# A change to a kernel

A Trainium2 kernel in Tile for eight cores. Each change is traced through the code before it is run; then its result is given, and at the end why.

## The inputs

From the reference program:

~~~python
D_MODEL = 1024
BATCH = 1
SEQ = 256
DEPTH = 2
HEAD_DIM = 64
MOBA_HEADS = 8
DSA_HEADS = 8
MOBA_BLOCK = 256
MOBA_TOPK = 3
MOBA_QCHUNK = 32
DSA_TOPK = 256
DSA_QBLOCK = 128
IDX_HEADS = 4
IDX_DIM = 64
REL_BUCKETS = 32
REL_MAX_DIST = 1024
MLA_HEADS = 16
MLA_Q_RANK = 384
MLA_KV_RANK = 256
MLA_NOPE = 64
MLA_ROPE = 32
MLA_V = 64
MLA_QK = MLA_NOPE + MLA_ROPE
MLA_QBLOCK = 128
ROPE_BASE = 10000.0
D_FF_DENSE = 2816
N_EXPERTS = 8
TOP_K = 2
D_FF_EXPERT = 3584
EPS = 1e-6
EVEN_IN_SIZES = [MOBA_HEADS * HEAD_DIM] * 3 + [DSA_HEADS * HEAD_DIM] * 3 + [IDX_HEADS * IDX_DIM, IDX_DIM, IDX_HEADS]
D_IN_EVEN = sum(EVEN_IN_SIZES)
ODD_IN_SIZES = [MLA_Q_RANK, MLA_KV_RANK, MLA_ROPE]
D_IN_ODD = sum(ODD_IN_SIZES)
kernel_name = "hybrid_moba_dsa_mla_moe"
_drawn_inputs = setup_float32
def setup_float32(seed: int = 0) -> dict:
    key = jax.random.key(0)
    ks = iter(jax.random.split(key, 40))
    f32 = jnp.float32
    def w(shape, fan_in):
        return jax.random.normal(next(ks), shape, f32) * (fan_in ** -0.5)
    def gain(shape):
        return 1.0 + 0.1 * jax.random.normal(next(ks), shape, f32)
    NE = (DEPTH + 1) // 2
    NO = DEPTH // 2
    return {
        "x": jax.random.normal(next(ks), (BATCH, SEQ, D_MODEL), f32),
        "rel_bias": 0.5 * jax.random.normal(next(ks), (REL_BUCKETS, MOBA_HEADS + DSA_HEADS), f32),
        "mix_norm_e": gain((NE, D_MODEL)),
        "w_in_e": w((NE, D_MODEL, D_IN_EVEN), D_MODEL),
        "moba_q_norm": gain((NE, HEAD_DIM)),
        "moba_k_norm": gain((NE, HEAD_DIM)),
        "dsa_q_norm": gain((NE, HEAD_DIM)),
        "dsa_k_norm": gain((NE, HEAD_DIM)),
        "w_out_e": w((NE, (MOBA_HEADS + DSA_HEADS) * HEAD_DIM, D_MODEL), (MOBA_HEADS + DSA_HEADS) * HEAD_DIM),
        "ffn_norm_e": gain((NE, D_MODEL)),
        "w_gate_e": w((NE, D_MODEL, D_FF_DENSE), D_MODEL),
        "w_up_e": w((NE, D_MODEL, D_FF_DENSE), D_MODEL),
        "w_down_e": w((NE, D_FF_DENSE, D_MODEL), D_FF_DENSE),
        "mix_norm_o": gain((NO, D_MODEL)),
        "w_in_o": w((NO, D_MODEL, D_IN_ODD), D_MODEL),
        "q_a_norm": gain((NO, MLA_Q_RANK)),
        "kv_a_norm": gain((NO, MLA_KV_RANK)),
        "w_uq": w((NO, MLA_Q_RANK, MLA_HEADS * MLA_QK), MLA_Q_RANK),
        "w_ukv": w((NO, MLA_KV_RANK, MLA_HEADS * (MLA_NOPE + MLA_V)), MLA_KV_RANK),
        "mla_q_norm": gain((NO, MLA_QK)),
        "mla_k_norm": gain((NO, MLA_QK)),
        "w_out_o": w((NO, MLA_HEADS * MLA_V, D_MODEL), MLA_HEADS * MLA_V),
        "ffn_norm_o": gain((NO, D_MODEL)),
        "w_router": w((NO, D_MODEL, N_EXPERTS), D_MODEL),
        "b_router": 0.01 * jax.random.normal(next(ks), (NO, N_EXPERTS), f32),
        "w_gate_o": w((NO, N_EXPERTS, D_MODEL, D_FF_EXPERT), D_MODEL),
        "w_up_o": w((NO, N_EXPERTS, D_MODEL, D_FF_EXPERT), D_MODEL),
        "w_down_o": w((NO, N_EXPERTS, D_FF_EXPERT, D_MODEL), D_FF_EXPERT),
    }
def setup_float32(seed=0):
    import zlib
    import numpy as np
    out = dict(_drawn_inputs(seed))
    spreads = {}
    factors = {}
    for name, (base, spread) in spreads.items():
        noise = np.random.default_rng([zlib.crc32(name.encode()), seed]).standard_normal(out[name].shape)
        drawn = base * np.exp(spread * noise) if base else spread * noise
        out[name] = __import__('jax').numpy.asarray(drawn.astype(out[name].dtype))
    for name, factor in factors.items():
        out[name] = (out[name] * factor).astype(out[name].dtype)
    return out
def setup_inputs():
    return {k: jnp.asarray(v).astype(jnp.bfloat16) for k, v in setup_float32(0).items()}
~~~

## The kernel

This version passes the check below. Parts that the changes do not touch are left out, as marked.

~~~python
import math
import ml_dtypes
import numpy as np
import concourse.bass as bass
import concourse.tile as tile
from concourse import mybir
BF = mybir.dt.bfloat16
F32 = mybir.dt.float32
AF = mybir.ActivationFunctionType
ALU = mybir.AluOpType
AX = mybir.AxisListType
EPS = 1e-6
NEG = -30000.0
# ... lines 14 to 31 left out
def _consts():
    i = np.arange(128)
    ident = np.eye(128)
    anti = np.eye(128)[::-1]
    tri = (i[:, None] < i[None, :]).astype(float)
    ones = np.ones((128, 128))
# ... lines 38 to 41 left out
    sel2 = np.zeros((128, 2, 32))
    sel2[i, 0, 2 * (i % 16)] = 1
    sel2[i, 1, 2 * (i % 16) + 1] = 1
    cb = np.concatenate([ident, anti, tri, ones, causal, bd, sel2.reshape(128, 64)], 1).astype(ml_dtypes.bfloat16)
    tok = (np.arange(2)[:, None, None] * 128 + np.arange(16)[None, :, None] + np.arange(8)[None, None, :] * 16).reshape(32, 8)
    ct = np.where(np.arange(256)[None, None, :] > tok[:, :, None], -1e30, 0.0).reshape(32, 2048).astype(ml_dtypes.bfloat16)
    iota1 = np.tile(np.arange(1, 257)[None], (128, 1))
    freqs = np.float32(10000.0) ** (-np.arange(16, dtype=np.float32) / 16)
    pos = np.arange(256, dtype=np.float32)
    ang = (pos[:, None] * freqs).astype(np.float32)
    c, s = np.cos(ang), np.sin(ang)
    cs = np.concatenate([np.ones((64, 256)), c.T, c.T, -s.T, s.T], 0)
    dup = np.zeros((128, 64))
    k32 = np.arange(32)
    for a in (64, 96):
# ... lines 57 to 63 stand in the diff
    oh[32] = np.where(d < 0, NEG, 0.0)
    return cb, cf, oh.astype(ml_dtypes.bfloat16), ct
def kernel(tc, ins, outs):
    nc = tc.nc
    V, S, G, T, SY = nc.vector, nc.scalar, nc.gpsimd, nc.tensor, nc.sync
# ... lines 69 to 75 left out
    with (
        tc.tile_pool(name="big", bufs=18) as big,
        tc.tile_pool(name="keep", bufs=1) as keep,
        tc.tile_pool(name="psum", bufs=8, space=bass.MemoryType.PSUM) as psp,
    ):
        wk0_cm = tc.tile_pool(name="wa", bufs=1)
# ... lines 82 to 84 left out
        pid_v = V.partition_id()
        pid_g = G.partition_id()
        def W(name):
            return big.tile([128, 4096], BF, tag="w", name=name)
        def P1(name, dt=F32):
            return psp.tile([128, 512 if dt == F32 else 1024], dt, tag="b", name=name)
        def mm(o, l, r, first, last):
            return T.matmul(o, l, r, start=first, stop=last)
        a1 = W("a1")
        x_sb = a1[:, 0:2048].rearrange("p (t d) -> p t d", t=2)
        hTh = a1[:, 2048:4096].rearrange("p (k t) -> p k t", k=8)
        a2 = W("a2")
        hTl = a2[:, 0:2048].rearrange("p (k t) -> p k t", k=8)
        a3 = W("a3")
        V.memset(a2[:, 0:1], 0.0)
        V.memset(a3[:, 0:1], 0.0)
        x_src = ins["x"][0]
        cb = keep.tile([128, 832], BF, name="cb")
        S.dma_start(out=cb[:], in_=cb_d[:])
        for t in range(2):
            SY.dma_start(out=x_sb[:, t, :], in_=x_src[t * 128:(t + 1) * 128, :])
        rb = wk0.tile([33, 2], BF, name="rb")
# ... lines 107 to 113 stand in the diff
        S.dma_start(out=grow0[:], in_=ins["mix_norm_e"][0].rearrange("(k p) -> k p", p=128))
        S.dma_start(out=oh[:], in_=oh_d[:])
        grow1 = wk0.tile([2, 128], BF, name="grow1")
        for i, (a, b) in enumerate((("moba_q_norm", "dsa_q_norm"), ("moba_k_norm", "dsa_k_norm"))):
            G.dma_start(out=grow1[i:i + 1, 0:64], in_=ins[a][0:1, :])
            G.dma_start(out=grow1[i:i + 1, 64:128], in_=ins[b][0:1, :])
        G.dma_start(out=cf[:], in_=cf_d[:])
        ident, anti, tri, ones, causal, bd64 = (cb[:, i * 128:(i + 1) * 128] for i in range(6))
        sel2 = cb[:, 768:832].rearrange("p (j c) -> p j c", j=2)
        identf = cf[:, 0:128]
        iota1 = cf[:, 128:384]
# ... lines 125 to 130 stand in the diff
        for g in range(2):
            SY.dma_start(out=rb[0:32, g:g + 1], in_=rb_src[:, g, bass.ds(pid, 1)])
        SY.dma_start(out=wi, in_=w_in[:, :, 3072:3396])
        wa_t = W("wa")
        wa = wa_t[:, 0:8 * 384].rearrange("p (k c) -> p k c", k=8)
        w_heads = w_in[:, :, 0:3072].rearrange("p k (g t h d) -> p k g t h d", g=2, t=3, h=8)
        for t in range(3):
            for g in range(2):
                SY.dma_start(
                    out=wa[:, :, t * 128 + g * 64:t * 128 + g * 64 + 64],
                    in_=w_in[:, :, bass.ds(pid * 64 + (g * 1536 + t * 512), 64)],
                )
        ctab = wk0.tile([32, 256], BF, name="ctab")
        SY.dma_start(out=ctab[:], in_=ct_d[:, bass.ds(pid * 256, 256)])
        r0 = 0
        gcol = {}
        for nm, n in (("ffn_norm_e", 8), ("mix_norm_o", 8), ("ffn_norm_o", 8), ("q_a_norm", 3), ("kv_a_norm", 2)):
# ... lines 148 to 151 left out
        SY.dma_start(out=xo[:], in_=x_src[bass.ds(pid * 32, 32), :])
        for i, nm in enumerate(("mla_q_norm", "mla_k_norm")):
            row = grow[r0 + i:r0 + 1 + i, :]
            G.dma_start(out=row[:, 0:96], in_=ins[nm][0:1, :])
            G.dma_start(out=row[:, 96:112], in_=ins[nm][0:1, 80:96])
            G.dma_start(out=row[:, 112:128], in_=ins[nm][0:1, 64:80])
        mq_c, mk_c = r0, r0 + 1
        wr = keep.tile([128, 8, 8], BF, name="wr")
        G.dma_start(out=wr[:], in_=ins["w_router"][0].rearrange("(k p) e -> p k e", p=128))
        br = keep.tile([32, 8], BF, name="br")
        G.dma_start(out=br[:], in_=ins["b_router"][0:1, :].broadcast_to([32, 8]))
        def after(dma, name):
            tc.add_manual_dep(dma.ins, name, mybir.DependencyInfo(mybir.DependencyClass.Sync, mybir.DependencyReason.DATA), reason="weight window")
        wg_src = ins["w_gate_o"][0, 0].rearrange("(k p) f -> p k f", p=128)
        wu_src = ins["w_up_o"][0, 0].rearrange("(k p) f -> p k f", p=128)
# ... lines 167 to 192 stand in the diff
        oT_all = keep.tile([128, 8, 32], BF, name="oT_all", tag="oTa")
        h1_all = keep.tile([128, 8, 256], BF, name="h1_all", tag="s4a")
# ... lines 195 to 201 stand in the diff
        G.memset(wk5[:, :, 32:64], 0.0)
        wuqx = keep.tile([128, 3, 2, 128], BF, name="wuqx")
        gq96 = keep.tile([128, 1], F32, name="gq96")
        caus2 = keep.tile([128, 128], BF, name="caus2")
        xoT = keep.tile([128, 8, 32], F32, name="xoT", tag="rA")
        def exchange(o, i, kind, pattern, stream, **sizes):
            kw = {kind: pattern}
            if sizes:
                kw["sizes"] = sizes
            if kind == "reduce":
                kw["op"] = ALU.add
            tcx = tc.collective(
                replica_groups=GROUPS, shared_outs=[o], shared_ins=[i] if kind == "reduce" else [], sems=1, stream=stream)
            with tcx as cc:
                (recv,) = cc.sems
                inc = cc.remote_dma_broadcast_einops(o, i, remote_sem=recv, **kw)
                cc.wait_inc(recv, inc, acquire=[o], acquire_for_writing=[i] if kind == "reduce" else [])
        if True:
# ... lines 220 to 232 left out
            epst = keep.tile([128, 1], F32, name="epst")
# ... lines 234 to 254 left out
            ho = wk.tile([128, 2, 8, 32], BF, name="ho")
# ... lines 256 to 263 left out
            for t in range(2):
                S.activation(dg[:, t, 0, :], ident, AF.Copy, scale=rsx[:, t:t + 1])
                V.scalar_tensor_tensor(dg[:, t, 1, :], ident, rsx[:, t:t + 1], dg[:, t, 0, :], ALU.mult, ALU.subtract)
            prs = P1("prs")
            for t in range(2):
                for hl in range(2):
                    mm(prs[0:64, t * 128:(t + 1) * 128], ones[:, 0:64], dg[:, t, hl, :], hl == 0, hl == 1)
            rsrow = wi_t[0:64, 3072:3584].bitcast(F32)
            S.activation(rsrow, prs[0:64, 0:256], AF.Copy)
            pik = P1("pik")
            for hl, hT in ((0, hTh), (1, hTl)):
                for k in range(8):
                    mm(pik[0:64, 0:256], wi[:, k, 256:320], hT[:, k, :], hl == 0 and k == 0, hl == 1 and k == 7)
            piq = P1("piq")
            piqv = piq[0:64, 0:256].rearrange("p (h a t) -> p h a t", h=4, a=2)
            for h in range(4):
# ... lines 280 to 289 stand in the diff
            V.tensor_tensor(ikh[:], pik[0:64, 0:256], rsrow, ALU.mult)
            V.tensor_tensor(ikf, pik[0:64, 0:256], rsrow, ALU.mult)
            V.tensor_tensor(ikl[:], ikf, ikh[:], ALU.subtract)
            iqa = wk.tile([64, 4, 32], F32, name="iqa")
            S.activation(iqa[:], piqv[:, :, 0, :], AF.Copy)
            iqf = wk.tile([64, 4, 32], F32, name="iqf")
            iqh = wk.tile([64, 128], BF, name="iqh")
            iql = wk.tile([64, 128], BF, name="iql")
            iqhv = iqh[:].rearrange("p (h t) -> p h t", h=4)
            V.tensor_tensor(iqhv, piqv[:, :, 1, :], iqa[:], ALU.add)
# ... lines 300 to 318 stand in the diff
            for r8 in range(8):
                V.max(out=m8[:], in_=src_)
                V.match_replace(out=sc[r8 % 2][:], in_to_replace=m8[:], in_values=src_, imm_value=-3e38)
                src_ = sc[r8 % 2][:]
            mown = wk.tile([32, 256], BF, name="mown")
            mask_i = V.tensor_scalar(mown[:], src_, -2e38, NEG, ALU.is_ge, ALU.mult)
            tc.keep_in_program_order(mask_i)
            maskb = wk.tile([128, 2, 256], BF, name="maskb")
            exchange(maskb[:], mown[:], "repeat", "R (j u) f -> S (R u) j f", "xm", j=2)
            def load_rows(src, name, n):
                t = W(name)
# ... lines 330 to 332 left out
            src_a = ins["w_out_e"][0, 0:512, :].rearrange("(k p) c -> p k c", p=64)
            src_b = ins["w_out_e"][0, 512:1024, :].rearrange("(k p) c -> p k c", p=64)
            for i in range(2):
                t, v = load_rows(ins["w_out_e"], f"woe{i}", 4)
                SY.dma_start(out=v[0:64], in_=src_a[:, i * 4:(i + 1) * 4, :])
                SY.dma_start(out=v[64:128], in_=src_b[:, i * 4:(i + 1) * 4, :])
                woe += [v[:, k, :] for k in range(4)]
            wge_t, wge = load_rows(ins["w_gate_e"], "wge", 8)
            SY.dma_start(out=wge, in_=ins["w_gate_e"][0].rearrange("(k p) c -> p k c", p=128))
# ... lines 342 to 349 stand in the diff
                t, v = load_rows(ins["w_in_o"], f"wio{i}", 4)
                after(SY.dma_start(out=v, in_=src[:, i * 4:(i + 1) * 4, :]), mask_i.ins.name)
                wio.extend(v[:, k, :] for k in range(4))
                wiov.append(v)
            wuu_t = W("wuu")
# ... lines 355 to 357 left out
            T.transpose(pg1[:, 0:2], grow1[:], ident[0:2, 0:2])
            gT1 = wk.tile([128, 2], F32, name="gT1")
            S.activation(gT1[:], pg1[:, 0:2], AF.Copy)
# ... lines 361 to 363 left out
            G.tensor_scalar(vee[:], ssx[:], EPS / 1024, EPS * EPS, ALU.mult, ALU.add)
            for t in range(2):
                G.tensor_scalar(dg[:, t, 2, :], ident, vee[:, t:t + 1], None, ALU.mult)
            pqk = P1("pqk")
            pqkv = pqk[:].rearrange("p (m t) -> p m t", m=2)
# ... lines 369 to 375 stand in the diff
            for m in range(2):
                mm(pms[:, m * 256:(m + 1) * 256], bd64, sqk[:, m * 256:(m + 1) * 256], True, False)
                for t in range(2):
                    mm(pms[:, m * 256 + t * 128:m * 256 + (t + 1) * 128], ones, dg[:, t, 2, :], False, t == 1)
            lnq = wk.tile([128, 512], F32, name="lnq")
            S.activation(lnq[:], pms[:], AF.Ln)
            rsq = lnq
            S.activation(rsq[:], lnq[:], AF.Exp, scale=-0.5)
            qkn = wa_t[:, 3104:3616].rearrange("p (m t) -> p m t", m=2)
            rsqv = rsq[:].rearrange("p (m t) -> p m t", m=2)
            for m, g_ in ((0, gq8[:]), (1, gT1[:, 1:2])):
                tc.keep_in_program_order(V.scalar_tensor_tensor(qkn[:, m, :], pqkv[:, m, :], g_, rsqv[:, m, :], ALU.mult, ALU.mult))
            pv = P1("pv")
            pvv = pv[:, 0:256].rearrange("p (t c) -> p t c", t=2)
# ... lines 390 to 397 left out
            T.transpose(pg[:, 0:64], grow[:], ident[0:64, 0:64])
            gT = keep.tile([128, 64], F32, name="gT")
            S.activation(gT[:], pg[:, 0:64], AF.Copy)
            pxo = P1("pxo", BF)
            for k in range(8):
                T.transpose(pxo[:, k * 32:(k + 1) * 32], xo[:, k * 128:(k + 1) * 128], ident[0:32, 0:32])
            S.activation(xoT[:], pxo[:, 0:256].rearrange("p (k t) -> p k t", k=8), AF.Copy)
            woo = []
            src_o = ins["w_out_o"][0].rearrange("(k p) c -> p k c", p=128)
            wo_v = [load_rows(ins["w_out_o"], f"woo{i}", 4)[1] for i in range(2)]
            for v in wo_v:
                woo.extend(v[:, k, :] for k in range(4))
            def load_woo(rows, g_i):
# ... lines 411 to 417 stand in the diff
                sm = pool.tile([128, 2, 2], F32, name=f"sm{tag}")
                rc = pool.tile([128, 2, 2], F32, name=f"rc{tag}")
                pbs = [pool.tile([128, 384], BF, name=f"pb{tag}{hi}") for hi in range(2)]
                dgr = pool.tile([128, 2, 2, 128], BF, name=f"dgr{tag}")
# ... lines 422 to 432 stand in the diff
                        if rq is not None:
                            r1 = rq[:, hi * 2 + t:hi * 2 + t + 1]
                            V.tensor_tensor(nmx[:, hi, t:t + 1], nmx[:, hi, t:t + 1], r1, ALU.mult)
                        kw = {} if rq is None else {"scale": r1}
                        cs_ = slice(t * 128, t * 128 + 128 * (t + 1))
                        S.activation(pbs[hi][:, cs_], segs[hi][t], AF.Exp, bias=nmx[:, hi, t:t + 1], accum_out=sm[:, hi, t:t + 1], **kw)
                for t in range(2):
                    for hi in range(2):
                        V.reciprocal(rc[:, hi, t:t + 1], sm[:, hi, t:t + 1])
# ... lines 442 to 448 stand in the diff
                    pts.append(ptp)
                for hi, (q, k, extra, vf) in enumerate(heads):
                    pt = pool.tile([128, 384], BF, name=f"ptb{tag}{hi}")
                    if hi == 0:
                        S.activation(pt[:], pts[hi][:, 0:384], AF.Copy)
                    else:
                        V.tensor_copy(out=pt[:], in_=pts[hi][:, 0:384])
# ... lines 456 to 466 stand in the diff
                            load_woo(((0, 0, 4), (1, 0, 1)), i_)
            def ex_m(t):
                return [(anti, hank[:, 0, 128 - t * 128:256], 0)]
            def ex_d(t):
                return [(anti, hank[:, 1, 128 - t * 128:256], 0), (ident, maskb[:, t, 0:128 * (t + 1)], 0)]
            attention(wk, [
# ... lines 473 to 475 left out
            exchange(oT_all[:], pl_dst[:].rearrange("p (s f) -> p s f", s=8), "rearrange", "R p S f -> S p R f", "x0")
# ... lines 477 to 507 left out
        with tc.tile_pool(name="wb", bufs=1) as wk:
# ... lines 509 to 517 left out
            i_ = V.tensor_tensor(h1[:], xg[:], rsb, ALU.mult)
# ... lines 519 to 538 left out
            for mp in range(4):
                pya = [P1(f"py{mp}{a}") for a in range(2)]
                for a in range(2):
                    m = mp * 2 + a
                    for f in range(3):
                        fs = 128 if f < 2 else 96
                        mm(pya[a][:, 0:256], wde[0:fs, f, m * 128:(m + 1) * 128], act[0:fs, f, :], f == 0, f == 2)
                for a in range(2):
                    m = mp * 2 + a
                    src = pya[a][:, 0:256].rearrange("p (s t) -> p s t", s=8)
                    if a == 0:
                        S.activation(ysb[:, :, m, :], src, AF.Copy)
                    else:
                        i_ = V.tensor_copy(out=ysb[:, :, m, :], in_=src)
# ... lines 553 to 559 stand in the diff
            for i in range(13):
                mm(pz_[:, 0:256], ones, ysb[:, 7].rearrange("p m t -> p (m t)"), True, True)
        with tc.tile_pool(name="wc", bufs=1) as wk:
            x2 = keep.tile([128, 8, 32], F32, name="x2", tag="rA")
            px2 = P1("px2")
            for r in range(8):
                mm(px2[:, 0:256], ident, xr[:, r, :], r == 0, r == 7)
            V.tensor_tensor(x2[:], x1[:], px2[:, 0:256].rearrange("p (k t) -> p k t", k=8), ALU.add)
            g0 = gcol["mix_norm_o"]
            h2 = wk.tile([128, 8, 32], BF, name="h2")
            V.tensor_tensor(h2[:], x2[:], gT[:, g0:g0 + 8].unsqueeze(2).broadcast_to([128, 8, 32]), ALU.mult)
# ... lines 571 to 604 left out
            V.tensor_tensor(cg_[:], pcv[:, 0:5, :], gT[:, g0:g0 + 5].unsqueeze(2).broadcast_to([128, 5, 32]), ALU.mult)
            lnc = wk.tile([128, 2, 32], F32, name="lnc")
            rsc = wk.tile([128, 2, 32], F32, name="rsc")
            for i, n_ in ((0, 384.0), (1, 256.0)):
                V.scalar_tensor_tensor(lnc[:, i, :], pcs[:, i * 32:i * 32 + 32], 1.0 / n_, vep[:], ALU.mult, ALU.add)
            S.activation(lnc[:], lnc[:], AF.Ln)
            S.activation(rsc[:], lnc[:], AF.Exp, scale=-0.5)
            V.tensor_tensor(c_my[:, 0:3, :], cg_[:, 0:3, :], rsc[:, 0:1, :].broadcast_to([128, 3, 32]), ALU.mult)
            i_ = V.tensor_tensor(c_my[:, 3:5, :], cg_[:, 3:5, :], rsc[:, 1:2, :].broadcast_to([128, 2, 32]), ALU.mult)
            load_chunks(3, i_)
            exchange(c_all.rearrange("p m (r t) -> p m r t", r=8), c_my[:], "repeat", "R p m t -> S p m R t", "x3")
# ... lines 616 to 621 stand in the diff
            rk = wk.tile([128, 2, 256], F32, name="rk")
            kt = wk.tile([128, 2, 256], BF, name="kt")
            pk, psk = [], []
            order = tc.keep_in_program_order
            V.tensor_tensor(sqp[:], c_all[0:32, 5, :], c_all[0:32, 5, :], ALU.mult)
            for h in range(2):
                pk.append(P1(f"pk{h}"))
                for k in range(2):
                    order(mm(pk[h][0:64, 0:256], wukv[:, k, h * 128:h * 128 + 64], c_all[:, 3 + k, :], k == 0, k == 1))
                order(S.activation(sqk[:, h, :], pk[h][0:64, 0:256], AF.Square))
            pq = P1("pq")
            for h in range(2):
                for k in range(3):
                    order(mm(pq[:, h * 256:(h + 1) * 256], wuqx[:, k, h, :], c_all[:, k, :], k == 0, k == 2))
                if h == 0:
                    for g in range(2):
                        psk.append(P1(f"psk{g}"))
                        order(mm(psk[g][:, 0:256], ones[0:32, :], sqp[:], True, False))
                        order(mm(psk[g][:, 0:256], ones[0:64, :], sqk[:, g, :], False, True))
            zq = wk.tile([128, 2, 256], BF, name="zq")
            V.scalar_tensor_tensor(zq[:], pq[:, 0:512].rearrange("p (h t) -> p h t", h=2), gq96[:],
                                   csT.unsqueeze(1).broadcast_to([128, 2, 256]), ALU.mult, ALU.mult)
            for h in range(2):
                order(S.activation(rk[:, h, :], psk[h][:, 0:256], AF.Ln, bias=epst[:], scale=1.0 / 96))
            for h in range(2):
                order(S.activation(rk[:, h, :], rk[:, h, :], AF.Exp, scale=-0.5))
# ... lines 648 to 674 stand in the diff
        if True:
            xe_t = wk.tile([128, 4096], BF, name="xe")
            G.memset(xe_t[:, 2048:4096], 0.0)
# ... lines 678 to 682 left out
            gb = gT[:, g0:g0 + 8].unsqueeze(2).broadcast_to([128, 8, 32])
# ... lines 684 to 695 left out
            pht = [P1(f"pht{i}", BF) for i in range(2)]
            for k in range(8):
                mm(plg[0:32, 0:8], xgh[:, k, :], wr[:, k, :], k == 0, False)
            for i in range(2):
                for k in range(4):
                    tc.keep_in_program_order(T.transpose(pht[i][0:32, k * 128:(k + 1) * 128], xgh[:, i * 4 + k, :], ident))
                if i == 0:
                    for k in range(8):
                        tc.keep_in_program_order(mm(plg[0:32, 0:8], xgl[:, k, :], wr[:, k, :], False, k == 7))
            hmy = wk.tile([32, 1024], BF, name="hmy")
            ln3 = wk.tile([32, 1], F32, name="ln3")
            rs3 = wk.tile([32, 1], F32, name="rs3")
            S.activation(ln3[:], pss3[0:32, 0:1], AF.Ln, bias=epst[0:32], scale=1.0 / 1024)
            S.activation(rs3[:], ln3[:], AF.Exp, scale=-0.5)
            lm = wk.tile([32, 16], F32, name="lm")
# ... lines 711 to 737 stand in the diff
                mm(pz3[:, 0:256], ones, xgl[:].rearrange("p k t -> p (k t)"), True, True)
            pgus = [P1(f"mgu{i}") for i in range(3)]
            for pgu in pgus:
                mm(pgu[:], zero[:], cb[:, 0:512], True, True)
        if True:
            silu_i = S.preload_act_table(AF.Silu)
            after(silu_i, em_i.ins.name)
            tc.keep_in_program_order(silu_i)
# ... lines 746 to 752 stand in the diff
            cnt = wk.tile([128, 1], mybir.dt.int32, name="cnt")
            V.tensor_scalar(cnt[:], pcn[:, 0:1], 1.0, None, ALU.max)
            pps = P1("pps")
            mm(pps[:, 0:1], tri, mk[:, 0:1], True, True)
            mm(pps[:, 1:2], tri, mk[:, 1:2], True, False)
# ... lines 758 to 764 stand in the diff
            xe = xe_t[:, 0:2048].rearrange("p (k s) -> p k s", k=8)
            yT = xe_t[:, 2048:4096].rearrange("p (m s) -> p m s", m=8)
            ac = wk.tile([128, 28, 256], BF, name="ac")
            ys = [wk.tile([128, 2, 256], BF, name=f"ys{i}") for i in range(2)]
            pieces = ((0, 4), (4, 2), (6, 1), (7, 1))
            part = [keep.tile([128, 2, n_ * 128], BF, name=f"part{i}", tag=("s4a", "s4b", "hmy2", "hmy3")[i]) for i, (u0, n_) in enumerate(pieces)]
            for j in range(2):
                V.tensor_scalar(pm[:, j, :], iota1, posm[:, j:j + 1], None, ALU.is_equal)
            rcv = [xch[:, u0 * 256:(u0 + n_) * 256].rearrange("p (j d) -> p j d", j=2) for u0, n_ in pieces]
            fin = xch[:, 2048:2304]
            fall = keep.tile([128, 2, 1024], BF, name="fall", tag="s4h")
            def reduce_in(i):
                exchange(rcv[i].rearrange("p j d -> p (j d)"), part[i][:].rearrange("p j d -> p (j d)"),
                         "rearrange", "R (S u) f -> S (R u) f", f"x6{i}", u=16)
            def send_out(i):
                u0, n_ = pieces[i]
                q0, q1 = u0 // 2, (u0 + n_ + 1) // 2
                w_ = min(n_, 2) * 128
# ... lines 783 to 787 left out
                r = slice(q0 * 32, q1 * 32)
                V.tensor_tensor(fin[r, c0:c0 + w_], pr[r, 0:w_], x3tm[r, c0:c0 + w_], ALU.add)
                for q in range(q0, q1):
                    c = slice(q * 256 + c0, q * 256 + c0 + w_)
                    exchange(fall[:, :, c], fin[q * 32:(q + 1) * 32, c0:c0 + w_], "repeat", "R (u j) d -> S (R u) j d", f"x7{u0}{q}", j=2)
# ... lines 793 to 816 stand in the diff
                regs = {}
                for e in (T, S, V):
                    r1, r4 = e.shape_register(0), e.shape_register(1)
# ... lines 820 to 823 left out
                for f in range(28):
                    c, fi = f // 4, f % 4
                    pgu = pgus[f % 3]
                    for w_, lst in ((0, mg), (1, mu)):
                        for k in range(8):
                            mm(dyn(T, pgu[:, w_ * 256:(w_ + 1) * 256]), lst[c][:, k, fi * 128:(fi + 1) * 128], dyn(T, xe[:, k, :]), k == 0, k == 7)
# ... lines 830 to 832 left out
                    if f == 8:
                        p3 = P1("p3")
# ... lines 835 to 844 stand in the diff
                                T.transpose(ppt[:, c_ * 256 + j * 128:c_ * 256 + (j + 1) * 128], pmg[:, j, c_ * 128:(c_ + 1) * 128], ident)
                        V.tensor_copy(out=pgt[:], in_=ppt[:, 0:512].rearrange("p (c t) -> p c t", c=2))
                groups = ((0, 2), (2, 2), (4, 2), (6, 1), (7, 1))
                pys = {}
                def down(u, mid=(), f0=0, f1=28):
                    if f0 == 0:
                        pys[u] = P1(f"mpy{u}")
                    py = pys[u]
                    for f in range(f0, f1):
                        if f == f0 + (f1 - f0) // 2:
                            for fn, a in mid:
                                fn(a)
                        mm(dyn(T, py[:, 0:256]), md[(u // 2) * 2 + f // 14][:, f % 14, (u % 2) * 128:(u % 2) * 128 + 128], dyn(T, ac[:, f, :]), f == 0, f == 27)
                    if f1 == 28:
                        V.tensor_copy(out=dyn(V, yT[:, u, :]), in_=dyn(V, py[:, 0:256]))
                def turn(g):
                    u0, n_ = groups[g]
                    pt_ = P1(f"pyt{g}", BF)
                    for c_ in range(2):
                        for m in range(n_):
                            T.transpose(pt_[:, (c_ * n_ + m) * 128:(c_ * n_ + m + 1) * 128], yT[:, u0 + m, c_ * 128:(c_ + 1) * 128], ident)
                    S.activation(ys[g % 2][:, :, 0:n_ * 128], pt_[:, 0:n_ * 256].rearrange("p (c d) -> p c d", c=2), AF.Copy)
                def scatter(g):
                    u0, n_ = groups[g]
                    pp = P1(f"pp{g}")
                    for j in range(2):
                        for c_ in range(2):
                            mm(pp[:, j * n_ * 128:(j + 1) * n_ * 128], pgt[:, c_, j * 128:(j + 1) * 128], ys[g % 2][:, c_, 0:n_ * 128], c_ == 0, c_ == 1)
                    pi = [i for i, (p0, _) in enumerate(pieces) if p0 <= u0][-1]
                    d0 = (u0 - pieces[pi][0]) * 128
                    S.activation(part[pi][:, :, d0:d0 + n_ * 128], pp[:, 0:n_ * 256].rearrange("p (j d) -> p j d", j=2), AF.Copy)
                    if u0 + n_ == sum(pieces[pi]):
                        reduce_in(pi)
                down(0)
                down(1)
                down(2, [(turn, 0)])
                down(3, [(scatter, 0)])
                down(4, [(turn, 1)])
# ... lines 883 to 891 stand in the diff
                send_out(1)
                send_out(2)
                send_out(3)
        wd_cm.__exit__(None, None, None)
~~~

## The check

Each version is built for the chip and then run in the instruction-level simulator with its race detector on. The run must end, and the outputs must be finite and agree with the reference within bounds. A version can fail by a data race, a semaphore race, a deadlock, NaN or inf, wrong values, a read of memory that it has not written, or a refusal by the build. The simulator fills memory that was never written with NaN and refuses most reads of bytes that still belong to an earlier tile. Tile gives a tile its slot at its first write; tiles of one tag take their slots in the order in which the code first writes them, while other ready work may be reordered; a deadlock over slots is found when the kernel is built.

## Change 1, to the kernel above

~~~diff
--- before.py
+++ after.py
@@ -57,7 +57,8 @@
         for b in (0, 32):
             dup[a + k32, b + k32] = 1
     sel = np.tile(np.eye(32), (4, 1))
-    cf = np.concatenate([ident, iota1, cs, dup, sel], 1).astype(np.float32)
+    hmask = (i[:, None] // 32 == np.arange(4)[None]).astype(float)
+    cf = np.concatenate([ident, iota1, cs, dup, sel, hmask], 1).astype(np.float32)
     d = 255 - np.arange(384)
     oh = np.zeros((33, 384))
     oh[_bucket(d), np.arange(384)] = (d >= 0).astype(float)
@@ -107,7 +108,7 @@
         rb_src = ins["rel_bias"].rearrange("b (g h) -> b g h", g=2)
         oh = wk0.tile([33, 384], BF, name="oh")
         V.memset(rb[:], 1.0)
-        cf = keep.tile([128, 736], F32, name="cf")
+        cf = keep.tile([128, 740], F32, name="cf")
         grow = wk0.tile([64, 128], BF, name="grow")
         V.memset(grow[:], 0.0)
         grow0 = wk0.tile([8, 128], BF, name="grow0")
@@ -125,6 +126,7 @@
         csT = cf[:, 384:640]
         dup = cf[:, 640:704]
         sel4 = cf[:, 704:736]
+        hmask = cf[:, 736:740]
         wi_t = W("wi")
         wi = wi_t[:, 0:2592].rearrange("p (k c) -> p k c", k=8)
         w_in = ins["w_in_e"][0].rearrange("(k p) c -> p k c", p=128)
@@ -167,26 +169,29 @@
         wd_src = ins["w_down_o"][0, 0].rearrange("(q p) d -> p q d", p=128)
         mg, mu, md = [], [], []
         chunks = [(l, n_, c) for c in range(7) for l, n_ in ((mg, "mg"), (mu, "mu"))] + [(md, "md", c) for c in range(8)]
-        half_done = []
+        partial = []
         def load_chunks(n, gate):
-            left = int(2 * n)
-            while left and (chunks or half_done):
-                if half_done:
-                    lo, hi, (lst, nm, c), t = 1, 2, *half_done.pop()
+            left = int(4 * n)
+            while left and (chunks or partial):
+                if partial:
+                    lo, (lst, nm, c), t = partial.pop()
                 else:
                     lst, nm, c = chunks.pop(0)
-                    lo, hi, t = 0, min(left, 2), W(f"{nm}{c}")
-                    if hi == 1:
-                        half_done.append(((lst, nm, c), t))
+                    lo, t = 0, W(f"{nm}{c}")
+                hi = min(4, lo + left)
+                if nm == "md" and c == 7 and lo == 0:
+                    hi = 2
+                if hi < 4:
+                    partial.append((hi, (lst, nm, c), t))
                 left -= hi - lo
                 if nm == "md":
                     v = t[:, 0:3584].rearrange("p (q d) -> p q d", q=14)
                     src_ = wd_src[:, (c % 2) * 14:(c % 2) * 14 + 14, (c // 2) * 256:(c // 2) * 256 + 256]
-                    r = slice(lo * 7, hi * 7)
+                    r = slice(lo * 7 // 2, hi * 7 // 2)
                 else:
                     v = t[:].rearrange("p (k f) -> p k f", k=8)
                     src_ = (wg_src if nm == "mg" else wu_src)[:, :, c * 512:(c + 1) * 512]
-                    r = slice(lo * 4, hi * 4)
+                    r = slice(lo * 2, hi * 2)
                 after(SY.dma_start(out=v[:, r], in_=src_[:, r]), gate.ins.name)
                 if lo == 0:
                     lst.append(v)
@@ -195,7 +200,7 @@
         c_all_t = keep.tile([128, 2048], BF, name="c_all", tag="s4b")
         c_all = c_all_t[:, 0:1536].rearrange("p (m t) -> p m t", m=6)
         hall = keep.tile([128, 2, 1024], BF, name="hall", tag="s4h")
-        call = keep.tile([128, 2, 24], BF, name="call")
+        call = keep.tile([128, 2, 16], BF, name="call")
         zero = keep.tile([128, 128], BF, name="zero")
         G.memset(zero[:], 0.0)
         wk5 = keep.tile([128, 8, 128], BF, name="wk5")
@@ -280,10 +285,12 @@
                 for k in range(8):
                     mm(piqv[:, h], wi[:, k, h * 64:(h + 1) * 64], ho[:, :, k, :], k == 0, k == 7)
             piw = P1("piw")
-            for h in range(4):
-                for hl in range(2):
-                    for k in range(8):
-                        mm(piw[h * 32:(h + 1) * 32, 0:1], ho[:, hl, k, :], wi[:, k, 320 + h:321 + h], hl == 0 and k == 0, hl == 1 and k == 7)
+            for hl in range(2):
+                for k in range(8):
+                    mm(piw[:, 0:4], ho[:, hl, k, :].unsqueeze(1).broadcast_to([128, 4, 32]), wi[:, k, 320:324], hl == 0 and k == 0, hl == 1 and k == 7)
+            pzw = P1("pzw")
+            for i in range(6):
+                mm(pzw[:, 0:256], ones, hTl[:, 7, :], True, True)
             ikf = wi_t[0:64, 3584:4096].bitcast(F32)
             ikh = wk.tile([64, 256], BF, name="ikh")
             ikl = wk.tile([64, 256], BF, name="ikl")
@@ -300,19 +307,20 @@
             V.tensor_tensor(iqf[:], piqv[:, :, 1, :], iqa[:], ALU.add)
             V.tensor_tensor(iql[:].rearrange("p (h t) -> p h t", h=4), iqf[:], iqhv, ALU.subtract)
             iw = wk.tile([128, 1], F32, name="iw")
-            V.tensor_copy(out=iw[:], in_=piw[:, 0:1])
+            iwj = wk.tile([128, 4], F32, name="iwj")
+            V.scalar_tensor_tensor(iwj[:], piw[:, 0:4], 1.0, hmask, ALU.mult, ALU.mult, accum_out=iw[:])
             psx = P1("psx")
             mm(psx[:, 0:256], iqh[:], ikh[:], True, False)
             mm(psx[:, 0:256], iql[:], ikh[:], False, False)
             mm(psx[:, 0:256], iqh[:], ikl[:], False, True)
             pzs = P1("pzs")
-            for i in range(4):
+            for i in range(5):
                 mm(pzs[:, 0:256], iqh[:], ikl[:], True, True)
             rl = wk.tile([128, 256], F32, name="rl")
             V.tensor_scalar(rl[:], psx[:, 0:256], 0.0, iw[:], ALU.max, ALU.mult)
             psm = P1("psm")
             mm(psm[0:32, 0:256], ident[0:32, 0:32], ctab[:], True, False)
-            mm(psm[0:32, 0:256], sel4, rl[:], False, True)
+            tc.keep_in_program_order(mm(psm[0:32, 0:256], sel4, rl[:], False, True))
             sc = [wk.tile([32, 256], F32, name=f"sc{i}") for i in range(2)]
             m8 = wk.tile([32, 8], F32, name="m8")
             src_ = psm[0:32, 0:256]
@@ -342,8 +350,8 @@
             wue_t, wue = load_rows(ins["w_up_e"], "wue", 8)
             SY.dma_start(out=wue, in_=ins["w_up_e"][0].rearrange("(k p) c -> p k c", p=128))
             wde_t, wde = load_rows(ins["w_down_e"], "wde", 3)
+            SY.dma_start(out=wde[0:96, 2, :], in_=ins["w_down_e"][0, 256:352, :])
             after(SY.dma_start(out=wde[:, 0:2, :], in_=ins["w_down_e"][0, 0:256, :].rearrange("(k p) c -> p k c", p=128)), mask_i.ins.name)
-            after(SY.dma_start(out=wde[0:96, 2, :], in_=ins["w_down_e"][0, 256:352, :]), mask_i.ins.name)
             wio, wiov = [], []
             src = ins["w_in_o"][0].rearrange("(k p) c -> p k c", p=128)
             for i in range(2):
@@ -369,7 +377,9 @@
             for m in range(2):
                 for hl, hT in ((0, hTh), (1, hTl)):
                     for k in range(8):
-                        mm(pqkv[:, m, :], wa[:, k, m * 128:(m + 1) * 128], hT[:, k, :], hl == 0 and k == 0, hl == 1 and k == 7)
+                        i_ = mm(pqkv[:, m, :], wa[:, k, m * 128:(m + 1) * 128], hT[:, k, :], hl == 0 and k == 0, hl == 1 and k == 7)
+                        if m == 0 and hl == 0 and k == 0:
+                            tc.keep_in_program_order(i_)
             sqk = a3[:, 3584:4096]
             S.activation(sqk, pqk[:], AF.Square)
             pms = P1("pms")
@@ -411,7 +421,7 @@
                 for i, a, b in rows:
                     after(SY.dma_start(out=wo_v[i][:, a:b], in_=src_o[:, i * 4 + a:i * 4 + b, :]), g_i.ins.name)
             pl_dst = keep.tile([128, 256], BF, name="oTp", tag="oTsend")
-            def attention(pool, heads, oTp, tag, rq=None):
+            def attention(pool, heads, oTp, tag, rq=None, mid=None):
                 po = P1("po" + tag)
                 segs = [[P1(f"pl{tag}{hi}{t}")[:, 0:128 * (t + 1)] for t in range(2)] for hi in range(2)]
                 nmx = pool.tile([128, 2, 2], F32, name=f"nmx{tag}")
@@ -422,11 +432,15 @@
                 for hi, (q, k, extra, vf) in enumerate(heads):
                     for t in range(2):
                         ex = extra(t)
-                        mm(segs[hi][t], q[:, t * 128:(t + 1) * 128], k[:, 0:128 * (t + 1)], True, not ex)
+                        i_ = mm(segs[hi][t], q[:, t * 128:(t + 1) * 128], k[:, 0:128 * (t + 1)], True, not ex)
+                        if tag == "o":
+                            tc.keep_in_program_order(i_)
                         for i, (l, r_, c0) in enumerate(ex):
                             e_i = mm(segs[hi][t][:, c0:], l, r_, False, i == len(ex) - 1)
                         if tag == "e" and hi == 1:
                             tc.keep_in_program_order(e_i)
+                    if hi == 0 and mid is not None:
+                        mid()
                 for t in range(2):
                     for hi in range(2):
                         V.tensor_reduce(nmx[:, hi, t:t + 1], segs[hi][t], AX.X, ALU.max, negate=True)
@@ -442,7 +456,7 @@
                         V.tensor_scalar(dgr[:, hi, t, :], ident, rc[:, hi, t:t + 1], None, ALU.mult)
                 pts = []
                 for hi in range(2):
-                    ptp = P1(f"pt{tag}{hi}")
+                    ptp = P1(f"pt{tag}{hi}", BF)
                     for i in range(3):
                         tc.keep_in_program_order(
                             mm(ptp[:, i * 128:(i + 1) * 128], pbs[hi][:, i * 128:(i + 1) * 128], dgr[:, hi, min(i, 1), :], True, True))
@@ -456,11 +470,11 @@
                     r = slice(hi * 64, hi * 64 + 64)
                     mm(po[r, 0:128], vf(0), pt[:, 0:128], True, True)
                     mm(po[r, 128:256], vf(0), pt[:, 128:256], True, False)
-                    mm(po[r, 128:256], vf(1), pt[:, 256:384], False, True)
-                    i_ = S.activation(oTp[r], po[r, 0:256], AF.Copy)
+                    i_ = mm(po[r, 128:256], vf(1), pt[:, 256:384], False, True)
+                    S.activation(oTp[r], po[r, 0:256], AF.Copy)
                     if hi == 1:
                         if tag == "o":
-                            load_chunks(1.5, i_)
+                            load_chunks(1.75, i_)
                         else:
                             after(SY.dma_start(out=wuq, in_=ins["w_uq"][0].rearrange("(k p) c -> p k c", p=128)), i_.ins.name)
                             after(SY.dma_start(out=wukv, in_=ins["w_ukv"][0].rearrange("(k p) c -> p k c", p=128)), i_.ins.name)
@@ -553,7 +567,7 @@
             gd = wk.tile([128, 2, 32], BF, name="gd")
             S.activation(gd[:, 0, :], ysb[:, 7, 7, :], AF.Copy)
             i_ = V.tensor_copy(out=gd[:, 1, :], in_=gd[:, 0, :])
-            load_chunks(2, i_)
+            load_chunks(2.25, i_)
             xr = keep.tile([128, 8, 256], BF, name="xr", tag="s4h")
             exchange(xr[:], ysb[:].rearrange("p s m t -> p s (m t)"), "rearrange", "R p S f -> S p R f", "x2")
             pz_ = P1("pzy")
@@ -616,6 +630,7 @@
             pz2 = P1("pz2")
             for i in range(24):
                 mm(pz2[:, 0:160], ones, csq[:].rearrange("p k t -> p (k t)"), True, True)
+            rq = wk.tile([128, 4], F32, name="rq")
             sqk = wk.tile([64, 2, 256], BF, name="sqk_o")
             sqq = wk.tile([96, 512], BF, name="sqq_o")
             sqp = wk.tile([32, 256], BF, name="sqp_o")
@@ -648,27 +663,27 @@
                 V.scalar_tensor_tensor(kt[0:64, h, :], pk[h][0:64, 0:256], gT[0:64, mk_c:mk_c + 1], rk[0:64, h, :], ALU.mult, ALU.mult)
                 G.tensor_tensor(kt[64:128, h, :], c_all[64:128, 5, :], rk[64:128, h, :], ALU.mult)
             order(S.activation(sqq[:], pq[0:96, 0:512], AF.Square))
-            psq = P1("psq")
-            for i in range(4):
-                mm(psq[:, i:i + 1], sqq[:, i * 128:(i + 1) * 128], ones[0:96, 0:1], True, True)
-            rq = wk.tile([128, 4], F32, name="rq")
-            S.activation(rq[:], psq[:, 0:4], AF.Ln, bias=epst[:], scale=1.0 / 96)
-            S.activation(rq[:], rq[:], AF.Exp, scale=-0.5)
             pv = P1("pv_o")
             pvv = pv[:, 0:256].rearrange("p (t c) -> p t c", t=2)
             wv = wukv.rearrange("p k (h x) -> p k h x", h=2)
             for t in range(2):
                 for k in range(2):
-                    mm(pvv[:, t, :], c_all[:, 3 + k, t * 128:(t + 1) * 128], wv[:, k, :, 64:128], k == 0, k == 1)
+                    order(mm(pvv[:, t, :], c_all[:, 3 + k, t * 128:(t + 1) * 128], wv[:, k, :, 64:128], k == 0, k == 1))
             vb = wk.tile([128, 2, 128], BF, name="vb")
-            S.activation(vb[:], pvv, AF.Copy)
             def ex_c(t):
                 return [(ident, caus2[:], 128 * t)]
+            def rms_q():
+                psq = P1("psq")
+                for i in range(4):
+                    tc.keep_in_program_order(mm(psq[:, i:i + 1], sqq[:, i * 128:(i + 1) * 128], ones[0:96, 0:1], True, True))
+                S.activation(rq[:], psq[:, 0:4], AF.Ln, bias=epst[:], scale=1.0 / 96)
+                S.activation(rq[:], rq[:], AF.Exp, scale=-0.5)
+                S.activation(vb[:], pvv, AF.Copy)
             oT2_all = keep.tile([128, 8, 32], BF, name="oT2_all", tag="oTa")
             oT2 = keep.tile([128, 256], BF, name="oT2", tag="oTsend")
             attention(wk, [
                 (zq[:, h, :], kt[:, h, :], ex_c, (lambda s_, h=h: vb[:, s_, h * 64:(h + 1) * 64])) for h in range(2)
-            ], oT2, "o", rq)
+            ], oT2, "o", rq, rms_q)
             exchange(oT2_all[:], oT2[:].rearrange("p (s f) -> p s f", s=8), "rearrange", "R p S f -> S p R f", "x4")
         wd_cm = tc.tile_pool(name="wd", bufs=1)
         wk = wd_cm.__enter__()
@@ -711,27 +726,32 @@
             lg, mx8 = lm[:, 0:8], lm[:, 8:16]
             V.scalar_tensor_tensor(lg, plg[0:32, 0:8], rs3[:], br[:], ALU.mult, ALU.add)
             V.max(out=mx8, in_=lg)
+            selm = wk.tile([32, 8], BF, name="selm")
+            tc.keep_in_program_order(V.tensor_scalar(selm[:], lg, mx8[:, 1:2], None, ALU.is_ge))
             nm1 = wk.tile([32, 1], F32, name="nm1")
             V.tensor_scalar(nm1[:], mx8[:, 0:1], -1.0, None, ALU.mult)
             em = wk.tile([32, 16], F32, name="em")
             em_i = S.activation(em[:], lm[:], AF.Exp, bias=nm1[:])
             S.activation(hmy[:, 0:512], pht[0][0:32, 0:512], AF.Copy, scale=rs3[:])
             tc.keep_in_program_order(em_i)
-            V.tensor_scalar(hmy[:, 512:1024], pht[1][0:32, 0:512], rs3[:], None, ALU.mult)
+            hb_i = V.tensor_scalar(hmy[:, 512:1024], pht[1][0:32, 0:512], rs3[:], None, ALU.mult)
+            tc.keep_in_program_order(hb_i)
+            selall = keep.tile([128, 2, 8], BF, name="selall")
             for i in range(2):
                 c = slice(i * 512, i * 512 + 512)
                 exchange(hall[:, :, c], hmy[:, c], "repeat", "R (u j) f -> S (R u) j f", f"x5{i}", j=2)
+                if i == 0:
+                    exchange(selall[:], selm[:], "repeat", "R (u j) f -> S (R u) j f", "x5m", j=2)
+            load_chunks(99, hb_i)
             e2 = wk.tile([32, 1], F32, name="e2")
             V.tensor_scalar(e2[:], em[:, 9:10], 1.0, None, ALU.add)
             V.reciprocal(e2[:], e2[:])
             sel = wk.tile([32, 8], F32, name="sel")
             V.scalar_tensor_tensor(sel[:], lg, mx8[:, 1:2], em[:, 0:8], ALU.is_ge, ALU.mult)
-            cmy = wk.tile([32, 24], BF, name="cmy")
-            V.tensor_scalar(cmy[:, 16:24], lg, mx8[:, 1:2], None, ALU.is_ge)
+            cmy = wk.tile([32, 16], BF, name="cmy")
             V.tensor_scalar(cmy[:, 0:8], sel[:], e2[:], None, ALU.mult)
             i_ = V.scalar_tensor_tensor(cmy[:, 8:16], sel[:], e2[:], cmy[:, 0:8], ALU.mult, ALU.subtract)
             exchange(call[:], cmy[:], "repeat", "R (u j) f -> S (R u) j f", "x5b", j=2)
-            load_chunks(99, i_)
             xch = W("xch")
             pz3 = P1("pz3")
             for i in range(13):
@@ -746,7 +766,7 @@
             cg = wk.tile([128, 2], F32, name="cg")
             mk = wk.tile([128, 2], BF, name="mk")
             x3tm = keep.tile([128, 256], F32, name="x3tm", tag="rA")
-            V.tensor_copy(out=mk[:].unsqueeze(2), in_=call[:, :, bass.ds(pid_v + 16, 1)])
+            V.tensor_copy(out=mk[:].unsqueeze(2), in_=selall[:, :, bass.ds(pid_v, 1)])
             pcn = P1("pcn")
             mm(pcn[:, 0:1], ones, mk[:, 0:1], True, False)
             mm(pcn[:, 0:1], ones, mk[:, 1:2], False, True)
@@ -758,7 +778,6 @@
             mm(pps[:, 1:2], ones, mk[:, 0:1], False, True)
             posm = wk.tile([128, 2], F32, name="posm")
             V.scalar_tensor_tensor(posm[:], pps[:, 0:2], 1.0, mk[:], ALU.add, ALU.mult)
-            V.tensor_tensor(cg[:].unsqueeze(2), call[:, :, bass.ds(pid_v, 1)], call[:, :, bass.ds(pid_v + 8, 1)], ALU.add)
             pm = wk.tile([128, 2, 256], BF, name="pm")
             pmg = wk.tile([128, 2, 256], BF, name="pmg")
             pgt = wk.tile([128, 2, 256], BF, name="pgt")
@@ -793,24 +812,20 @@
                 if (u0 + n_) % 2 == 0:
                     c = slice(q0 * 256, q1 * 256)
                     SY.dma_start(out=out[0][:, c].rearrange("(p j) d -> p j d", j=2), in_=fall[:, :, c])
-            def gather(h):
-                pxe = P1(f"pxe{h}")
-                pxev = pxe[:].rearrange("p (k s) -> p k s", k=2)
-                for k in range(2):
-                    kk = h * 2 + k
-                    for j in range(2):
-                        mm(pxev[:, k, :], hall[:, j, kk * 128:(kk + 1) * 128], pm[:, j, :], j == 0, j == 1)
-                if h == 3:
-                    S.activation(xe[:, 6, :], pxev[:, 0, :], AF.Copy)
-                    V.tensor_copy(out=xe[:, 7, :], in_=pxev[:, 1, :])
-                elif h % 2 == 0:
-                    S.activation(xe[:, h * 2:h * 2 + 2, :], pxev, AF.Copy)
-                else:
-                    V.tensor_copy(out=xe[:, h * 2:h * 2 + 2, :], in_=pxev)
+            def gather():
+                for k0, n_, e in ((0, 2, S), (2, 2, V), (4, 2, S), (6, 1, V), (7, 1, S)):
+                    pxe = P1(f"pxe{k0}")
+                    pxev = pxe[:, 0:n_ * 256].rearrange("p (k s) -> p k s", k=n_)
+                    for k in range(n_):
+                        for j in range(2):
+                            mm(pxev[:, k, :], hall[:, j, (k0 + k) * 128:(k0 + k + 1) * 128], pm[:, j, :], j == 0, j == 1)
+                    if e is S:
+                        S.activation(xe[:, k0:k0 + n_, :], pxev, AF.Copy)
+                    else:
+                        V.tensor_copy(out=xe[:, k0:k0 + n_, :], in_=pxev)
             ET = mybir.EngineType
             with tc.manual_schedule(engines={ET.PE, ET.Activation, ET.DVE}):
-                for h in range(4):
-                    gather(h)
+                gather()
                 nv = nc.values_load(
                     cnt[0:1, 0:1], engines=[ET.PE, ET.Activation, ET.DVE],
                     min_val=1, max_val=256, skip_runtime_bounds_check_because="a sum of 256 flags that are 0 or 1, at least 1")
@@ -835,10 +850,11 @@
                         for k in range(8):
                             T.transpose(p3[(k // 2) * 32:(k // 2) * 32 + 32, (k % 2) * 128:(k % 2 + 1) * 128], x3[:, k, :], identf)
                         V.tensor_copy(out=x3tm[:], in_=p3[:, 0:256])
-                    if f == 1:
+                    if f == 5:
+                        V.tensor_tensor(cg[:].unsqueeze(2), call[:, :, bass.ds(pid_v, 1)], call[:, :, bass.ds(pid_v + 8, 1)], ALU.add)
                         for j in range(2):
                             V.tensor_scalar(pmg[:, j, :], iota1, posm[:, j:j + 1], cg[:, j:j + 1], ALU.is_equal, ALU.mult)
-                    if f == 4:
+                    if f == 10:
                         ppt = P1("ppt", BF)
                         for c_ in range(2):
                             for j in range(2):
@@ -883,9 +899,12 @@
                 down(5, [(scatter, 1)])
                 down(6, [(turn, 2)], 0, 14)
                 down(7, [(scatter, 2)], 0, 14)
-                down(6, (), 14, 28)
+                down(6, (), 14, 21)
+                down(7, (), 14, 21)
                 send_out(0)
-                down(7, [(turn, 3)], 14, 28)
+                down(6, (), 21, 28)
+                down(7, (), 21, 28)
+                turn(3)
                 scatter(3)
                 turn(4)
                 scatter(4)
~~~

### Trace

1. The diff, in order:
- `_consts` adds `hmask` to `cf`, which goes from 736 to 740 columns, with a view `cf[:, 736:740]`.
- `load_chunks` counts quarters of a tile of tag "w" instead of halves.
- `call` shrinks from 24 to 16 columns.
- `piw` becomes one [128,4] product, and `pzw` is a new PSUM tile. `iw` comes from a masked sum through `iwj`.
- `pzs` has five matmuls. One `psm` matmul and the first `pqkv` matmul are pinned in program order.
- The `wde` tail DMA loses its gate.
- `attention` gains `mid`, pins its "o" matmuls and declares `ptp` as BF. Its gates move from the copy to the matmul.
- `psq`, `rq` and `vb` move into `rms_q`.
- The router sends `selm` to `selall` on stream "x5m", and `load_chunks(99)` moves earlier.
- `cg` moves to f == 5 and `ppt` to f == 10. `gather` uses five PSUM tiles. The tail interleaves `down(6)` and `down(7)`.

2. `hmask`. The widths are 128+256+256+64+32 = 736, plus 4 = 740, so the slice matches. Row p is 1 in column p//32. The `piw` stationary operand is [128,4,32] with a zero step over heads, so output row h*32+t carries token t. Column h of `piw` carries head h's weight. The mask keeps column p//32, which is what the old code wrote in rows h*32 to h*32+31. `scalar_tensor_tensor` has one PSUM tensor input and one SBUF input, so the one-PSUM-input rule holds. `accum_out` sums four terms, three of them zero, from fully written columns. Closed.

3. `pzw`. Could an extra bank starve a slot? The nearby tiles are `prs`, `pik`, `piq`, `piw`, `pzw`, `psx`, `pzs` and `psm`. Nothing reads `pzw`, so its slot returns after six matmuls. `prs` goes once `rsrow` is copied, and `pik` and `piq` go on reads that do not depend on later tiles. No cycle.

4. `load_chunks`. The calls run 2.5, 2.25, 3, 1.75, then 99, which is 10, 9, 12, 7, then 396 quarters.
- First call: mg0 and mu0 whole, then mg1 quarters 0-2, left in `partial`.
- Second call: two quarters finish mg1, one whole tile follows, then three quarters of the next. Third call: one quarter finishes it, two whole tiles follow, then three quarters of the next.
- Fourth call: one quarter, then one whole tile, then two quarters of the next, left in `partial`.
- Last call: the rest. md7 has `hi = 2`, goes into `partial`, and is finished as 2 to 4.

For md the rows are 0, 3, 7, 10, 14, and for mg/mu 0, 2, 4, 6, 8, without a gap. `lst.append(v)` runs only at lo == 0. Closed.

5. `load_chunks(99)` before "x5b". There are 22 chunks plus `xch` against 18 slots, so the last md tiles need mg/mu slots that the expert loop frees. Does the moved `cg` at f == 5 then wait on an exchange behind those DMAs? The exchange carries no printed data edge to a chunk. Its issuing queue is not printed, so no cycle can be shown.

6. `ptp`. The new line is `ptp = P1(f"pt{tag}{hi}", BF)`, a [128,1024] bf16 tile, 2 KiB. What writes it is `mm(ptp[:, i * 128:(i + 1) * 128], pbs[hi][...], dgr[:, hi, min(i, 1), :], True, True)`. `mm` returns `T.matmul(o, l, r, start=first, stop=last)`, an ordinary matmul. The stationary operand is the exponentials, and the moving operand is a diagonal scaled by `rc`. Is it a transpose in the hardware's sense? Its result is transposed and scaled, but the call is not `T.transpose`, and the moving matrix is not an identity. The other printed BF tiles, `pxo`, `pht`, `pyt` and `ppt`, are written by `T.transpose`. The Trainium skill's PSUM page gives TensorE output on trn2 as fp32, except for transposes, which write the input dtype. Both `attention` calls reach this line, with i = 0, 1, 2 for each head: twelve matmuls whose output dtype that rule does not admit. No printed line converts the output or sets a transpose mode. This one stays open as a fault.

7. The numbers if that were accepted: `pt` is BF anyway, so the rounding would occur one step sooner, and columns 0 to 383 are all written before the copy. Nothing else fails there.

8. `rms_q`. First-write order is the `pk`, `pq` and `psk` tiles, `pv_o`, two segments, `psq`, two more segments. The ninth tile, `psq`, needs a slot back. The segments before it read `kt`, whose producers are the readers of `pk`, so those slots can return by then. `sqq` is written ahead of `psq`, and `rq` and `vb` are written inside `mid`, before the loop that reads `rq` and the matmuls that read `vb`. No missing writer.

9. `selall`. `selm` is [32,8], and the pattern places R*16+u rows with j = 2: 8*16 = 128 partitions. `mk` reads column `pid_v`, 0 to 7, and the exchange acquires `selall`. `call` now holds columns 0 to 15, and `cg` reads `pid_v` and `pid_v + 8`, at most 15. `cg` precedes both `pmg` writes at f == 5, and `ppt` reads `pmg` at f == 10. Closed.

10. `gather` covers k 0-1, 2-3, 4-5, 6 and 7: eight columns, each tile its own bank and one reader. In the tail, `down(6)` and `down(7)` accumulate in separate tiles over 0-14, 14-21, 21-28, with start at 0 and stop at 27. `turn(3)` follows u = 6's evacuation, and `turn(4)` follows u = 7's. The removed `wde` gate was only a load window, and the matmul gates are timing edges beside Tile's own dependencies.

11. Weighing. The forecast is a refusal at build on the bf16 output of the `ptp` matmuls. It would come before any run, on every schedule, and no other place yields a demonstrated fault. What remains uncertain is whether the builder tolerates a single-shot matmul (start and stop both true) into bf16 PSUM; the stated trn2 rule says it should not.

Verdict before the run: the build refuses it (chance of passing: 38 in 100).

### Result

The version was refused by the build.

~~~text
AssertionError: matmul: the stationary operand (lhsT) lowers to [[512, 128], [0, 4], [1, 32]], which must be a [K, M] pattern with exactly one free dimension (got 3 dims including the partition dim); slice or rearrange lhsT so its free dims merge (the compiler back end: "RHS AP can only have one free dimension")
~~~

## Trying a fix

The message names a stationary operand of pattern [[512, 128], [0, 4], [1, 32]]. That is `ho[:, hl, k, :].unsqueeze(1).broadcast_to([128, 4, 32])` in the new `piw` matmul: a row of `ho` is 2*8*32 = 512 elements, the head dim has step 0 and count 4, and tokens have step 1. A step of 0 cannot merge with the next dim, so two free dims remain where one is allowed. Step 2 closed this line on its arithmetic alone. To keep the wide `piw` matmuls, a repair must supply 128 real columns in the order h*32+t. A replicated tile keeps the 16 wide matmuls, which four column tiles each would undo. Its slot is shared with the later `lnq`. No other printed stationary operand has two free dims. Separately, the bf16 `ptp` of step 6 breaks the trn2 output rule and returns to fp32.

~~~diff
--- before.py
+++ after.py
@@ -285,8 +285,11 @@
                 for k in range(8):
                     mm(piqv[:, h], wi[:, k, h * 64:(h + 1) * 64], ho[:, :, k, :], k == 0, k == 7)
+            hor = wk.tile([128, 16, 128], BF, name="hor", tag="hor")
+            V.tensor_copy(out=hor[:].rearrange("p a (h t) -> p a h t", h=4),
+                          in_=ho[:].rearrange("p l k t -> p (l k) t").unsqueeze(2).broadcast_to([128, 16, 4, 32]))
             piw = P1("piw")
             for hl in range(2):
                 for k in range(8):
-                    mm(piw[:, 0:4], ho[:, hl, k, :].unsqueeze(1).broadcast_to([128, 4, 32]), wi[:, k, 320:324], hl == 0 and k == 0, hl == 1 and k == 7)
+                    mm(piw[:, 0:4], hor[:, hl * 8 + k, :], wi[:, k, 320:324], hl == 0 and k == 0, hl == 1 and k == 7)
             pzw = P1("pzw")
             for i in range(6):
@@ -388,5 +391,5 @@
                 for t in range(2):
                     mm(pms[:, m * 256 + t * 128:m * 256 + (t + 1) * 128], ones, dg[:, t, 2, :], False, t == 1)
-            lnq = wk.tile([128, 512], F32, name="lnq")
+            lnq = wk.tile([128, 512], F32, name="lnq", tag="hor")
             S.activation(lnq[:], pms[:], AF.Ln)
             rsq = lnq
@@ -457,5 +460,5 @@
                 pts = []
                 for hi in range(2):
-                    ptp = P1(f"pt{tag}{hi}", BF)
+                    ptp = P1(f"pt{tag}{hi}")
                     for i in range(3):
                         tc.keep_in_program_order(
~~~

Each stationary slice of `hor` is one contiguous run of 128 columns, so the refused pattern is gone and the values stay those of `ho`. `hor` takes 4 KiB per partition where `lnq` took 2 KiB, so the pool grows by 2 KiB; its left-out tiles make the space total uncertain. `lnq` waits only for the `piw` matmuls, which do not depend on it. The main remaining risk is a later fault in the streams, slots or races that this early refusal hid. Chance of passing: 70 in 100.

The patched version was refused by the build.

~~~text
(Matmult: I-1629)Source Kernel "test_kernel:timed_kernel"File "kernel.py",line 854 [INTERNAL_ERROR] [NCC_IBIR151] PSUM partition on transpose matrix multiplication outputs must be 0, got partition 32 instead! - Please open a support ticket at https:/issues/new. You may also be able to obtain more information using the 'XLA_IR_DEBUG' and 'XLA_HLO_DEBUG' environment variables.
~~~

### A second try, on top of the first

The operand pattern of the first message is gone, and the patched build now stops elsewhere: the first cause held and another refusal shows. The hunk headers and the three lines added by the first patch put line 854 at `T.transpose(p3[(k // 2) * 32:(k // 2) * 32 + 32, ...], x3[:, k, :], identf)`. For k = 0 and 1 its output starts at PSUM partition 0; for k = 2 it starts at 32, the partition named in the message, and later at 64 and 96. The change left this line alone, and the printed code does not show why it passed before. The outputs must stay in four quadrants, as `x3tm` is copied from all of `p3`. An ordinary matmul against `identf` yields the same layout without transpose mode. Other printed transposes start at partition 0.

~~~diff
--- before.py
+++ after.py
@@ -852,5 +852,5 @@
                         p3 = P1("p3")
                         for k in range(8):
-                            T.transpose(p3[(k // 2) * 32:(k // 2) * 32 + 32, (k % 2) * 128:(k % 2 + 1) * 128], x3[:, k, :], identf)
+                            mm(p3[(k // 2) * 32:(k // 2) * 32 + 32, (k % 2) * 128:(k % 2 + 1) * 128], x3[:, k, :], identf, True, True)
                         V.tensor_copy(out=x3tm[:], in_=p3[:, 0:256])
                     if f == 5:
~~~

Ordinary fp32 matmuls with 32 output partitions, as here, may write PSUM from partition 32, 64 or 96, and the fp32 product with an identity keeps the layout, with at most a rounding far inside bf16 bounds. Each output is a single group, so clearing the bits of its bank and quadrant loses no data. `x3` is likely fp32, as its transpose with `identf` suggests. The weights are left-out transposes with the same slip and races that only a later stage reports. Chance of passing: 66 in 100.

The patched version passed the check.

The run confirms that `hor` and the ordinary matmul into `p3` cure both refusals for the check; the patched version was not run on a chip. The sixteen wide `piw` matmuls stay, at the cost of a copy and of a slot that `lnq` must wait for. The return of `ptp` to fp32 gives up a part of the change, and no run tested it alone. That `x3` is fp32 rests on a left-out line.

## Why change 1 failed

The rule that decides the first refusal is the builder's own: `lhsT` must be a [K, M] pattern with exactly one free dimension. Before the change each `piw` matmul took `ho[:, hl, k, :]` and reached its 32 output rows through the slice of `piw`, so the repetition over heads never entered an operand.

The second refusal has another rule, stated by the compiler back end: the output of a transpose matmul must start at PSUM partition 0. An ordinary matmul is not held to it, and the base kernel already wrote `piw` at later quadrants with ordinary matmuls. The `p3` transposes stood unchanged in a kernel that passed, and nothing printed shows what protected them there.

The return of `ptp` to P1's default F32 follows the trn2 output rule.

On a chip. The build refuses this version, so no program exists and nothing reaches a chip.

The trace in hindsight. The refusal was foreseen from a wrong cause: step 6 decided it on `ptp`, which neither message names.

Step 2 describes the operand truly, "stationary operand is [128,4,32] with a zero step over heads", but its "Closed" is false: that is the operand refused.

Step 11 is false in "no other place yields a demonstrated fault"; step 2's operand is one. The trace also did not look at the unchanged `p3` transposes, which the second message refused.

The `ptp` fault stays open: the PSUM page's fp32 rule supports it, but no run had it as the only suspect, and the patched version has F32 tiles there. Step 5 left the exchange's issuing queue open because it is not printed; the run that passed keeps `load_chunks(99, hb_i)` where the change put it.

To carry over. When a matmul's stationary operand is rebuilt with `unsqueeze` and `broadcast_to`, lower it to step and count pairs and check that all its free dimensions merge into one; a zero-step repeat ahead of a token dimension does not.
